# A change to a kernel

A Trainium2 kernel in raw Bass. Each change is traced through the code before it is run; then its result is given, and at the end why.

## The inputs

From the reference program:

~~~python
D_MODEL = 1024
BATCH = 1
SEQ = 256
DEPTH = 2
GRID_W = 64
CTX_LEN = 256
NORM_EPS = 1e-6
MLA_HEADS = 8
MLA_Q_RANK = 256
MLA_KV_RANK = 128
MLA_NOPE = 64
MLA_ROPE = 32
MLA_V = 64
MLA_WIDTH = MLA_HEADS * MLA_V
ROPE_BASE = 10000.0
Q_BLOCK = 128
POOL_WINDOWS = (2, 4, 8, 16)
POOL_WIDTH = 512
POOL_GROUP = POOL_WIDTH // len(POOL_WINDOWS)
GLA_HEADS = 4
GLA_DK = 64
GLA_DV = 128
GLA_KW = GLA_HEADS * GLA_DK
GLA_WIDTH = GLA_HEADS * GLA_DV
GLA_GATE_RANK = 16
GLA_TAU = 16.0
GLA_CHUNK = 64
N_BRANCH = 3
IN_NAMES = ('mla_q', 'mla_kv', 'mla_kr', 'mla_gate', 'pool_x', 'pool_gate',
            'gla_q', 'gla_k', 'gla_v', 'gla_af', 'gla_ab', 'gla_gate', 'merge')
IN_SIZES = (MLA_Q_RANK, MLA_KV_RANK, MLA_ROPE, MLA_WIDTH, POOL_WIDTH, POOL_WIDTH,
            GLA_KW, GLA_KW, GLA_WIDTH, GLA_GATE_RANK, GLA_GATE_RANK, GLA_WIDTH, N_BRANCH * D_MODEL)
D_IN = sum(IN_SIZES)
CHUNK = 64
N_LEFT_CHUNKS = 8
BAND = (N_LEFT_CHUNKS + 1) * CHUNK
HEAD_DIM = 64
def setup_inputs(seed=0):
    out = dict(first_inputs(seed))
    for name, value in second_inputs(seed + 1).items():
        if name != "x":
            out[name + "_2"] = value
    return out
def setup_inputs(seed=0):
    import zlib
    import numpy as np
    out = dict(_drawn_inputs(seed))
    spreads = {}
    factors = {'mla_q_norm': 8.0,
     'mla_kv_norm': 3.703,
     'gla_af_b': 3.636,
     'gla_ab_b': 3.651,
     'rg_b_a_2': 54.526,
     'rg_b_i_2': 27.386}
    for name, (base, spread) in spreads.items():
        noise = np.random.default_rng([zlib.crc32(name.encode()), seed]).standard_normal(out[name].shape)
        drawn = base * np.exp(spread * noise) if base else spread * noise
        out[name] = jnp.asarray(drawn.astype(out[name].dtype))
    for name, factor in factors.items():
        out[name] = (out[name] * factor).astype(out[name].dtype)
    return out
~~~

## The kernel

This version passes the check below. Parts that the changes do not touch are left out, as marked.

~~~python
import itertools
import math
import concourse.bass as bass
from concourse import mybir
from contextlib import ExitStack
P = 128
D = 1024
KT = D // P
SEQ, CTX = 256, 256
TOK = CTX + SEQ
DEPTH = 2
QR, KVR = 256, 128
# ... lines 13 to 15 left out
NCH = TOK // GCH
# ... lines 17 to 22 left out
HALF = 8 * P
LINE = 64
PLAN = {}
def plan():
    at = 0
    for l in range(DEPTH):
        for name, n in (("mod", 12), ("win", 12), ("gv", 2), ("merge", 18), ("wout", 4)):
# ... lines 30 to 41 left out
    at = 0
# ... lines 43 to 57 left out
def mla_units(l):
    return [(h + e, qb, CTX if qb < 2 else TOK) for h in range(0, HEADS, 2) for qb in range(0 if l == 0 else 2, 4) for e in range(2)]
b2_units = [(h, qb, SEQ) for h in range(HEADS) for qb in range(2)]
FIRST = (0, 1, 6, 7)
PROJECTED = (((0, 0, "q"), (1, 0, "k"), (3, 1, "q")), ((0, 0, "q"), (0, 0, "k"), (1, 1, "q")))
ROWS_AT = {}
MOD_START, MOD_FIRST, MOD_ALL = 8, 16, 24
MOD_SET = (0, 1, 2, 5, 3, 4)
def mod_step(p):
    return (p - MOD_START) * 3
def mod_halves(p):
    s, rows_ = MOD_SET[p // 4], p % 4
    at = [4 * quarter + rows_ for quarter in (2 * s, 2 * s + 1)]
# ... lines 71 to 74 left out
ROWS_AT.update({mod_step(p): p // 4 for p in range(MOD_START, MOD_FIRST) if p % 4 == 3})
POOLED_AT = ({21: 0, 23: 1, 25: 2, 26: 3}, {8: 0, 9: 1, 10: 2, 11: 3})
LOGITS_AT = (27, 12)
def steps_of(l):
# ... lines 79 to 81 left out
    for i, item in enumerate(blocks):
        place[i * len(place) // len(blocks)].append(item)
    if l == 0:
        for p in range(MOD_START, MOD_FIRST):
            place[mod_step(p) + 2].append(("m", p))
    return place
def stream():
    order, at = [], {}
    def group(name, plan, first, count):
        at[name] = len(order)
        order.extend(range(2 * plan + first, 2 * plan + first + count))
    def mod_pair(p):
        at["m", 0, p] = len(order)
        order.extend(mod_halves(p) if p >= MOD_START else first_halves(p))
    for p in range(MOD_START):
        mod_pair(p)
    for l in range(DEPTH):
        win = PLAN["win", l]
        for b in FIRST:
# ... lines 101 to 114 left out
        group(("wout", l), PLAN["wout", l], 0, 8)
        if l == 0:
            for p in range(MOD_FIRST, MOD_ALL):
                mod_pair(p)
    group("stick_qk", PLAN["attn_qk"], 8, 8)
    group("stick_v", PLAN["attn_v"], 4, 4)
    group("rel_qk", PLAN["attn_qk"], 0, 8)
    group("rel_v", PLAN["attn_v"], 0, 4)
    group("attn_out", PLAN["attn_out"], 0, 8)
    group("gate_up0", PLAN["gate_up0"], 0, 44)
    group("down0", PLAN["down0"], 0, 22)
    group("rg_x", PLAN["rg_in"], 8, 8)
    group("rg_a0", PLAN["rg_ai"], 0, 1)
    group("rg_i0", PLAN["rg_ai"], 2, 1)
    group("rg_gate", PLAN["rg_in"], 0, 3)
    group("rg_a1", PLAN["rg_ai"], 1, 1)
    group("rg_i1", PLAN["rg_ai"], 3, 1)
    group("rg_gate2", PLAN["rg_in"], 3, 5)
    group("rg_out", PLAN["rg_out"], 0, 8)
    group("gate_up1", PLAN["gate_up1"], 0, 44)
    group("down1", PLAN["down1"], 0, 22)
    return order, at
STREAM, AT = stream()
WHOLE = {AT["m", 0, p] + c for p in range(MOD_ALL) for c in range(2)}
SPLITS = list(itertools.accumulate(int(k not in WHOLE) for k in range(HALVES)))
def ahead(k, count):
    while k < HALVES - 1 and count:
        k += 1
        count -= k not in WHOLE
    return k
def asked_for():
    order, held = [], []
    for k in range(AT["z", 0, FIRST[-1]] + 1, HALVES):
        if k in WHOLE and k < AT["merge", 0]:
            held.append([k, 2])
            continue
        order.append(k)
        for item in held:
            item[1] -= 1
        order += [j for j, left in held if not left]
        held = [item for item in held if item[1]]
    return order
BLOCK2 = AT["stick_qk"]
# ... lines 158 to 163 stand in the diff
        return [13, 15, 14, 16]
    if k < 12:
        return [0, 1, 2, 3, 5, 14, 16]
    if k < AT["z", 0, FIRST[0]]:
        return [0, 1, 2, 3, 5]
    if k < AT["g", 0, 0]:
        return [4, 6, 7, 17]
    if k in WHOLE and k < AT["merge", 0]:
        return [25, 26]
    if k < AT["merge", 0] + END:
        return [0, 1, 2, 3]
    if k < AT["wout", 0] + 8:
        return [0, 1, 2, 3, 7, 17]
    if k < AT["m", 0, MOD_FIRST + 4]:
# ... lines 178 to 197 stand in the diff
          (32, DOWN_LATE, AT["down0"]), (33, DOWN_LATE, AT["down0"]),
          (9, BLOCK2, AT["wout", 1] + 3), (11, LATE, AT["wout", 1] + 8), (12, LATE, AT["wout", 1] + 8))
def slots():
# ... lines 201 to 209 stand in the diff
SLOT, NTH, BEFORE = slots()
LEAD = 7
CHUNKS = ((0, 1), (1, 2), (2, 4), (4, 6), (6, 8))
RING = (0, 1, 2, 3, 6, 7)
FILL = (0, 1, 2)
FILLED = ((3, 0), (1, 1), (1, 1), (1, 1), (2, 1))
PARTS = (2, 2, 1, 1)
DOWN = (4, 5, 2, 3, 6, 7, 0, 1)
TAIL = 3
OLD = 3
RG_MORE = 5
RG_HI = (11, 11, 12, 13, 14, 15, 16, 16)
RG_LO = (11, 11, 11, 11, 11, 12, 13, 14)
def down_more(u):
    return min(5, u // 3)
def rg_gate_of(j):
    return AT["rg_gate"] + j if j < 3 else AT["rg_gate2"] + j - 3
def program(nc, x_t, wstream, small, vecs, consts, rel, consts2, out_t):
    f32 = mybir.dt.float32
    f32r = mybir.dt.float32r
    ALU = mybir.AluOpType
    ACT = mybir.ActivationFunctionType
    AX = mybir.AxisListType.X
    CT, XT, AT_ = slice(0, CTX), slice(CTX, TOK), slice(0, TOK)
    LN_EXP, EXP_TANH = "natural_log_exp_and_others", "exp_and_others"
    with ExitStack() as ctx:
        base = (nc.sbuf_base + 2 * LINE - 1) // (2 * LINE) * 2 * LINE
        KB_ = 1024
        def sb(name, at, *shape, dt=f32):
# ... lines 239 to 246 stand in the diff
            at += (4 * math.prod(shape) + 63) // 64 * 64
            return t
        V, C = held("V", NVEC), held("C", NCONST)
        MOD, AMOD, GPOST = held("MOD", DEPTH * 3 * KT, 2), held("AMOD", DEPTH * KT, 2), held("GPOST", DEPTH * KT, 2)
# ... lines 251 to 269 stand in the diff
        M0 = sb("M0", even(32), KT, TOK)
        SQ = sb("SQ", even(56), KT, TOK)
        PA0, PB0 = sb("PA0", even(72), 2, TOK), sb("PB0", even(76), TOK)
        RA, RB = sb("RA", even(129), TOK), sb("RB", even(131), TOK)
        CV = [sb(f"CV{i}", a, KT, 32) for i, a in enumerate((even(109), even(133), even(138)))]
        MROW = [sb(f"MROW{i}", a, 512) for i, a in enumerate((even(103), even(78)))]
        SQ3 = sb("SQ3", even(121), 3, TOK)
        WIDE = [TOK, SEQ]
        ZG = [sb(f"ZG{l}", (even, kb)[l](32), 12, w) for l, w in enumerate(WIDE)]
        YL = [sb(f"YL{l}", (even, kb)[l](32), 12, w, dt=f32r) for l, w in enumerate(WIDE)]
        YH = [sb(f"YH{l}", (even(133), kb(134))[l], 4, w, dt=f32r) for l, w in enumerate(WIDE)]
        Z = sb("Z", even(56), 12, TOK)
        VG = sb("VG", even(80), 4, 512)
        SW = sb("SW", even(88), SW_MORE + NSW)
        VM = sb("VM", even(142), 4, 512)
        QB, KB = sb("QB", even(109), 4, TOK), sb("KB", even(117), 4, TOK)
        PR, PT = sb("PR", even(105), 2, 512), sb("PT", even(125), 4, 512)
        ROPET = sb("ROPET", even(151) + 64, SEQ)
# ... lines 288 to 307 stand in the diff
        TT_ = sb("TT", aS, 4, TW)
        RR_ = sb("RR", aS + 6 * KB_, 2, TW)
        PT2 = sb("PT2", aS + 12 * KB_, 2, TW)
        Z2 = sb("Z2", aA, 16, SEQ)
        BT = sb("BT", aA + 16 * KB_, HEADS, TW)
        SNR = sb("SNR", aA + 28 * KB_, TW, dt=f32r)
        IDR = sb("IDR", aA + 28 * KB_ + 1536, P, dt=f32r)
        RST = sb("RST", aA + 30 * KB_, TW)
        VA = sb("VA", aA + 32 * KB_, 2, 512)
        VS = sb("VS", aA + 36 * KB_, 2, 512)
        AH = sb("AH", aA + 40 * KB_, KT, SEQ, dt=f32r)
        AL = sb("AL", aA + 48 * KB_, KT, SEQ, dt=f32r)
        HH = sb("HH", aA, FB, SEQ, dt=f32r)
        HL = sb("HL", aA + 22 * KB_, FB, SEQ, dt=f32r)
        T1 = sb("T1", aS, 2, SEQ)
# ... lines 323 to 330 stand in the diff
        CL = sb("CL", aA + 24 * KB_, KT, SEQ, dt=f32r)
        RG = sb("RG", aA + 32 * KB_, KT, SEQ)
        DEC = sb("DEC", aA + 40 * KB_, KT, SEQ)
        MUL = sb("MUL", aA + 48 * KB_, KT, SEQ)
        IG = sb("IG", aS, KT, SEQ)
        GT = sb("GT", aS + 8 * KB_, KT, SEQ)
        BANK = [ctx.enter_context(nc.psum_tensor(f"B{i}", [P, 512], f32)) for i in range(8)]
        S = BANK[4:6]
        def raw_of(k):
            return RAW[SLOT[k]][:, :]
        def hi_of(k):
            return WH[SLOT[k]][:, :]
        def lo_of(k):
            return WL[SLOT[k]][:, :]
        ones = C[:, C_ONES:C_ONES + 256]
        ident = C[:, C_ID:C_ID + P]
        rows_r = slice(KR, KR + ROPE)
        cos, sin = C[rows_r, C_COS:C_COS + SEQ], C[rows_r, C_SIN:C_SIN + SEQ]
        rows_t = slice(QKD, P)
        sin_t = C[rows_t, C_SIN:C_SIN + SEQ]
        strict_neg, causal_neg = X[:, 2:4, CT], X[:, 4:6, CT]
        def c_rep(t):
            return t[:, :, :].rearrange("p k (r c) -> p k r c", c=2)
        def c_pairs():
            return V[:, VEC["c"]:VEC["c"] + 2 * KT].rearrange("p (k c) -> p k c", c=2).unsqueeze(2).to_broadcast([P, KT, 16, 2])
        def vec(name, i):
            return V[:, VEC[name] + i:VEC[name] + i + 1]
        def tokens(l, b):
            return AT_ if l == 0 or b < 4 else XT
        def query_tokens(l):
            return AT_ if l == 0 else XT
        def unit_of(u):
            return u % 2, u // 2
        raw_in = [sem(f"raw_in{i}") for i in range(NSLOT)]
        hi_ready, lo_ready, halves_done = sem("hi_ready"), sem("lo_ready"), sem("halves_done")
        v_in, c_in, const_in, small_in, bias_in, out_done = (
            sem("v_in"), sem("c_in"), sem("const_in"), sem("small_in"), sem("bias_in"), sem("out_done"))
        x_in = [sem(f"x_in{i}") for i in range(KT // 2)]
        bank_free = [sem(f"bank_free{i}") for i in range(8)]
        dve_step, act_step, pool_step = sem("dve_step"), sem("act_step"), sem("pool_step")
        cv_ready, select_ready, sel_ready, shift_ready = sem("cv_ready"), sem("select_ready"), sem("sel_ready"), sem("shift_ready")
        sq_added = sem("sq_added")
# ... lines 373 to 377 left out
        gate_t, pool_done, pm_ready, lg_mm, sp_ready = sem("gate_t"), sem("pool_done"), sem("pm_ready"), sem("lg_mm"), sem("sp_ready")
        expo_ready, exp_ready, kd_ready, kdt_mm = sem("expo_ready"), sem("exp_ready"), sem("kd_ready"), sem("kdt_mm")
        att_mm, st_mm, go_ready = sem("att_mm"), sem("st_mm"), sem("go_ready")
        og_ready, og_sum, og_rstd, ygla_ready = sem("og_ready"), sem("og_sum"), sem("og_rstd"), sem("ygla_ready")
        yh_ready, y_ready = sem("yh_ready"), sem("y_ready")
        mg_step, mg_ready, x_mid = sem("mg_step"), sem("mg_ready"), sem("x_mid")
        silu_ready, hraw_ready, hh_ready, hl_ready = sem("silu_ready"), sem("hraw_ready"), sem("hh_ready"), sem("hl_ready")
        msq_ready, xsq_ready, acc_ready, sum_ready = sem("msq_ready"), sem("xsq_ready"), sem("acc_ready"), sem("sum_ready")
        xsq_added = sem("xsq_added")
        r1_ready, r2_ready, r2t_ready = sem("r1_ready"), sem("r2_ready"), sem("r2t_ready")
        old_hi, old_lo, old_done, more_hi, more_lo = sem("old_hi"), sem("old_lo"), sem("old_done"), sem("more_hi"), sem("more_lo")
        mr_step, x_new, nh_ready, nl_ready = sem("mr_step"), sem("x_new"), sem("nh_ready"), sem("nl_ready")
        score_ready, w_soft, p_ready, max_ready, e_ready, a_turned, a_done, ah_ready = (
            sem("score_ready"), sem("w_soft"), sem("p_ready"), sem("max_ready"), sem("e_ready"), sem("a_turned"), sem("a_done"), sem("ah_ready"))
        bt_ready, down_ready = sem("bt_ready"), sem("down_ready")
        pad_ready, wide_ready = sem("pad_ready"), sem("wide_ready")
        tap_ready, conv_ready, conv_hi, conv_lo = sem("tap_ready"), sem("conv_ready"), sem("conv_hi"), sem("conv_lo")
        in_gate, rg_gate, rate_ready = sem("in_gate"), sem("rg_gate"), sem("rate_ready")
        dec_ready, sq_dec, mul_ready, mult_ready, gelu_ready, y_raw, y_hi, y_lo = (
            sem("dec_ready"), sem("sq_dec"), sem("mul_ready"), sem("mult_ready"), sem("gelu_ready"), sem("y_raw"), sem("y_hi"), sem("y_lo"))
        block = ctx.enter_context(nc.Block())
        class Count:
            def __init__(self):
                self.n = {}
            def next(self, s, k=1):
                self.n[s.name] = self.n.get(s.name, 0) + k
                return self.n[s.name]
            def at(self, s):
                return self.n.get(s.name, 0)
        class Banks:
            def __init__(self):
                self.n = [0] * 8
                self.turn = 0
            def take(self, b):
                self.n[b] += 1
                return self.n[b]
            def ring(self, ring):
                self.turn += 1
                return ring[(self.turn - 1) % len(ring)]
        where, proj_at, second = {}, {}, []
        @block.sync
        def _(sp):
# ... lines 420 to 426 stand in the diff
                        sp.wait_ge(halves_done, BEFORE[k])
# ... lines 428 to 434 stand in the diff
            for i, arrived in enumerate(x_in):
                sp.dma_start(X[:, 2 * i:2 * i + 2, :], x_t[:, 2 * i:2 * i + 2, :]).then_inc(arrived, 16)
            for p in range(2):
                first_pair(p)
            for k in range(z0, z0 + 4):
                half(k)
            for p in range(2, MOD_START):
                first_pair(p)
            sp.dma_start(C[:, C_MASK:], consts[:, C_MASK:]).then_inc(const_in, 16)
            for k in asked_for():
                half(k)
            for c, (k0, k1) in enumerate(CHUNKS):
                sp.wait_ge(x_new, 4 * len(CHUNKS) + c + 1)
                sp.dma_start(out_t[:, k0:k1, :], X[:, k0:k1, XT]).then_inc(out_done, 16)
            sp.wait_ge(out_done, 16 * len(CHUNKS))
        @block.gpsimd
        def _(pool):
            n = Count()
            p = nc.gpsimd
            def link(ins):
                ins.then_inc(pool_step, 1)
                pool.wait_ge(pool_step, n.next(pool_step))
            def sum_blocks(ready, src, pa, pb, blocks, ready_of):
                for b in range(4, blocks + 1, 2):
                    pool.wait_ge(ready, n.at(ready) + ready_of(b))
                    if b == 4:
                        link(p.tensor_tensor(pa[:, :, :], src[:, 0:2, :], src[:, 2:4, :], ALU.add))
                    else:
                        link(p.tensor_tensor(pa[:, :, :], pa[:, :, :], src[:, b - 2:b, :], ALU.add))
                p.tensor_tensor(pb[:, :], pa[:, 0, :], pa[:, 1, :], ALU.add).then_inc(acc_ready, 1)
            def post_sum(blocks):
                sum_blocks(msq_ready, SQ2, PA, PB_, blocks, lambda b: b)
                n.next(msq_ready, KT)
            def hidden(i):
                for f in range(FB):
                    j = FB * i + f + 1
                    raw = HRAW[:, f % 3, :]
                    pool.wait_ge(hraw_ready, j)
                    p.tensor_copy(HH[:, f, :], raw).then_inc(hh_ready, 1)
                    pool.wait_ge(hh_ready, j)
                    p.tensor_tensor(HL[:, f, :], raw, HH[:, f, :].bitcast(f32), ALU.subtract).then_inc(hl_ready, 1)
            pool.wait_ge(halves_done, AT["z", 0, FIRST[0]])
# ... lines 477 to 494 left out
            pool.wait_ge(halves_done, AT["m", 0, MOD_FIRST + 7])
            small_weights(1)
            padding(1)
            pool.wait_ge(halves_done, AT["wout", 1] + 3)
            rel_q = rel.rearrange("p (h q) t -> p h q t", q=2)
            pool.dma_start(X[:, 0:6, CT], consts2).then_inc(bias_in, 16)
# ... lines 501 to 508 left out
            post_sum(4)
        @block.tensor
        def _(pe):
            n = Count()
            banks = Banks()
            mm = nc.tensor.matmul
            def take(b, *key):
                count = banks.take(b)
                if count > 1:
                    pe.wait_ge(bank_free[b], count - 1)
                if key:
                    where[key] = (b, count)
                return BANK[b]
            def taken_out(*key):
                b, count = where[key]
                pe.wait_ge(bank_free[b], count)
            def product(out, pairs):
                for i, (w, x) in enumerate(pairs):
                    last = mm(out, w, x, start=i == 0, stop=i == len(pairs) - 1)
                return last
            def keep_busy(out, count):
                for _ in range(count):
                    mm(out[:, 0:P], ident, ident, start=True, stop=True)
            def product3(out, k, terms):
                passes = [(w, a) for t, xh, xl in terms for w, a in ((hi_of(k), xh), (hi_of(k), xl), (lo_of(k), xh))
                          for w in [w[:, t * P:(t + 1) * P]]]
                return product(out, passes)
            def some_columns(k0, outs, xh, xl, kts, lower):
                for i, kt in enumerate(kts):
                    yield kt
                    cols = slice(kt * P, (kt + 1) * P)
                    for h, out in enumerate(outs):
                        if i == 0:
                            pe.wait_ge(lo_ready, SPLITS[k0 + h])
                        mm(out, hi_of(k0 + h)[:, cols], xh(kt, h), start=i == 0, stop=False)
                        mm(out, lo_of(k0 + h)[:, cols], xh(kt, h), start=False, stop=False)
                    lower(kt)
                    for h, out in enumerate(outs):
                        last = mm(out, hi_of(k0 + h)[:, cols], xl(kt, h), start=False, stop=i == KT - 1)
                        if i == KT - 1:
                            last.then_inc(halves_done, 1)
# ... lines 550 to 556 stand in the diff
                        last = mm(bank[at:at + 32, :], cv[:, 2 * (p % 4) + j, :], raw_of(k + c)[:, j * 512:(j + 1) * 512],
                                  start=p % 4 == 0, stop=p % 4 == 3, tile_position=(0, at))
                last.then_inc(halves_done, 2)
# ... lines 560 to 566 stand in the diff
                        last = mm(bank[at:at + 32, 0:256], CV[0][:, 4 * (p % 2) + j, :], raw_of(k + c)[:, j * 256:(j + 1) * 256],
                                  start=p % 2 == 0 and j < 2, stop=p % 2 == 1 and j >= 2, tile_position=(0, at))
                last.then_inc(halves_done, 2)
            def mod_turn(bank, rows, blocks=4):
                for m in range(blocks):
                    last = mm(bank[:, 4 * m:4 * m + 4], rows[:, m * P:(m + 1) * P], SELT[:, :], start=True, stop=True)
                return last
            def residual_sum(l):
                bank = take(5, "rs", l)
                if l == 0:
                    n.next(sq_ready, KT // 2)
                    pe.wait_ge(sq_added, 1)
                    mm(bank[:, :], ones[:, 0:P], SQ[:, 0, :], start=True, stop=True).then_inc(sq_sum, 1)
                    return
                rows = take(7, "m", 5)
                for p in range(MOD_FIRST + 4, MOD_ALL):
                    mod_pair(p, rows, CV[2])
                    if p == MOD_ALL - 2:
                        late_turn(4, 4)
                for k in range(KT):
                    if k == 4:
                        late_turn(5, 6)
                    if k % 2 == 0:
                        pe.wait_ge(sq_ready, n.next(sq_ready))
                    last = mm(bank[:, :], ones[:, 0:P], SQ[:, k, :], start=k == 0, stop=k == KT - 1)
                last.then_inc(sq_sum, 1)
            def late_turn(s, b):
                bank = take(b, "turn", s)
                taken_out("m", s)
                mod_turn(bank, MROW[1]).then_inc(sel_ready, 1)
            def post_sum_part(bank, w, pb, sq, first):
                pe.wait_ge(acc_ready, n.next(acc_ready))
                mm(bank[:, 0:w], ones[:, 0:P], pb[:, :], start=True, stop=False)
                for m in range(first, KT - 1):
                    pe.wait_ge(msq_ready, n.at(msq_ready) + m + 1)
                    mm(bank[:, 0:w], ones[:, 0:P], sq[:, m, :], start=False, stop=False)
            def post_sum_end(bank, w, sq):
                pe.wait_ge(msq_ready, n.next(msq_ready, KT))
                mm(bank[:, 0:w], ones[:, 0:P], sq[:, KT - 1, :], start=False, stop=True).then_inc(sum_ready, 1)
            def column(k, out, xh, xl):
                pe.wait_ge(lo_ready, SPLITS[k])
                last = product3(out, k, [(kt, xh(kt), xl(kt)) for kt in range(KT)])
                last.then_inc(halves_done, 1)
            def column_before_sums(k, out, xh, xl, old):
# ... lines 611 to 613 left out
                post_sum_part(sums, SEQ, PB_, SQ2, 6)
                post_sum_end(sums, SEQ, SQ2)
# ... lines 616 to 626 left out
            def first_block(l):
                t, w = query_tokens(l), WIDE[l]
# ... lines 629 to 652 left out
                for i, b in enumerate(FIRST):
                    ts = tokens(l, b)
                    outs.append(take(i, "z", l, b)[:, 0:ts.stop - ts.start])
                keep_busy(outs[0], (9, 12)[l])
                def first_rows(kt, hs):
                    x = [(XH[l][:, kt, tokens(l, FIRST[h])], XL[l][:, kt, tokens(l, FIRST[h])]) for h in hs]
                    ks = [AT["z", l, FIRST[h]] for h in hs]
# ... lines 660 to 799 left out
                for u in range(-2, last_u + 1):
# ... lines 801 to 805 left out
                    for kind, i in place[u + 2]:
                        if kind == "m":
                            if i == MOD_START:
# ... lines 809 to 868 left out
                def attended(u):
# ... lines 870 to 875 left out
                    for c in range(first, NCH):
# ... lines 877 to 879 left out
                        for e in range(2):
                            r = slice(e * GDK, (e + 1) * GDK)
                            last = mm(outs[e][:, (c - first) * GCH:(c - first + 1) * GCH], ST[r, step, :], QE[r, c * GCH:(c + 1) * GCH],
# ... lines 883 to 914 left out
                k0 = AT["wout", l]
# ... lines 916 to 919 left out
                pb, sq = (PB0, SQ) if l == 0 else (PB_, SQ2)
# ... lines 921 to 923 left out
                if l == 0:
                    pe.wait_ge(cv_ready, 3)
                    bank = take(6, "m", 4)
                    for p in range(MOD_FIRST, MOD_FIRST + 4):
# ... lines 928 to 943 left out
            def added_part(i):
                k = AT[f"gate_up{i}"]
                out = take(banks.ring(RING))
                for kt in range(KT):
                    cols = slice(kt * P, (kt + 1) * P)
                    pe.wait_ge(more_hi, KT * i + kt + 1)
                    mm(out[:, 0:SEQ], hi_of(k)[:, cols], MH[i][:, kt, :], start=kt == 0, stop=False)
                    mm(out[:, 0:SEQ], lo_of(k)[:, cols], MH[i][:, kt, :], start=False, stop=False)
                    pe.wait_ge(more_lo, KT * i + kt + 1)
                    last = mm(out[:, 0:SEQ], hi_of(k)[:, cols], ML[i][:, kt, :], start=False, stop=kt == KT - 1)
# ... lines 954 to 977 left out
            def ffn(i):
# ... lines 979 to 999 left out
                for m in range(KT):
                    if m == KT - 1:
                        sums = take(4)
                        post_sum_part(sums, SEQ, PB_, SQ2, 4)
# ... lines 1004 to 1010 left out
                post_sum_end(sums, SEQ, SQ2)
# ... lines 1012 to 1128 left out
                    last.then_inc(halves_done, 1)
                mixed(AT["rg_a0"], 0)
                mixed(AT["rg_i0"], 0)
                for j in range(3):
                    gate(j)
                mixed(AT["rg_a1"], 1)
                mixed(AT["rg_i1"], 1)
                for j in range(3, KT):
                    gate(j)
                k0 = AT["rg_out"]
                outs = [take(banks.ring(RING))[:, 0:SEQ] for _ in range(3)]
                for kt in some_columns(k0, outs, lambda kt, h: CH[:, kt, :], lambda kt, h: CL[:, kt, :], range(KT),
                                       lambda kt: pe.wait_ge(y_lo, 1 + kt // 2)):
                    if kt == KT // 2:
                        keep_busy(BANK[4], 9)
                    pe.wait_ge(y_hi, 1 + kt // 2)
                for i in range(3, 7):
                    column(k0 + i, take(banks.ring(RING))[:, 0:SEQ], lambda kt: CH[:, kt, :], lambda kt: CL[:, kt, :])
                column_before_sums(k0 + 7, take(banks.ring(RING))[:, 0:SEQ], lambda kt: CH[:, kt, :], lambda kt: CL[:, kt, :],
                                   lambda: old_part(1, range(OLD)))
            for l in range(DEPTH):
                first_block(l)
            banks.turn = 0
            second.extend(banks.n)
            second[4] -= 1
            attention()
            ffn(0)
            recurrence()
            ffn(1)
        @block.scalar
        def _(act):
            n = Count()
            banks = Banks()
            split = [0]
            A = nc.scalar.activation
            def tables(name):
                nc.scalar.preload_act_table_set(name)
            def link(ins):
                ins.then_inc(act_step, 1)
                act.wait_ge(act_step, n.next(act_step))
            def hi_upto(k):
                while split[0] <= min(k, HALVES - 1):
# ... lines 1171 to 1177 stand in the diff
                act.wait_ge(bank_free[b], count)
            def free(*key):
                return bank_free[where[key][0]]
            def root(key, src, out, scale, ready):
                b, count = where[key]
                A(out, src, ACT.Ln, bias=EPS, scale=scale).then_inc(bank_free[b], 1)
                act.wait_ge(bank_free[b], count)
                A(out, out, ACT.Exp, scale=-0.5).then_inc(ready, 1)
            def bank_of(*key):
                return BANK[where[key][0]]
            def more(l, f):
                return (2 if l == 1 and f > 1 else 0) + max(0, min(2, f - END + 1))
            EPS = V[:, NVEC - 1:NVEC]
            act.wait_ge(v_in, 16)
            cv = V[:, VEC["c"]:VEC["c"] + 2 * KT]
            link(A(cv, cv, ACT.Silu))
            A(c_rep(CV[0]), c_pairs(), ACT.Copy).then_inc(cv_ready, 1)
            tables(LN_EXP)
            lam = V[:, VEC["lam"]:VEC["lam"] + KT]
            link(A(LT[:, 0, :], lam, ACT.Abs))
            link(A(LT[:, 0, :], LT[:, 0, :], ACT.Exp, scale=-1.0))
            A(LT[:, 0, :], LT[:, 0, :], ACT.Ln, bias=1.0).then_inc(soft_ready, 1)
            def late_rows(s):
                b, count = where["m", s]
                act.wait_ge(halves_done, AT["m", 0, 4 * s + 3] + 2)
                A(MROW[1][:, :], BANK[b][:, :], ACT.Copy).then_inc(bank_free[b], 1)
            def residual_root(l):
                act.wait_ge(sq_sum, l + 1)
                root(("rs", l), BANK[5][:, :], RA[:, :], 1.0 / D, rstd_ready)
            def first_block(l):
                t, w = query_tokens(l), WIDE[l]
                zg, yh, sg, mg = ZG[l], YH[l], SG[l], MG[l]
                lead = (4 if l == 0 else 5) - 2
                if l == 0:
                    for k in range(0, KT, 2):
                        act.wait_ge(x_in[k // 2], 16)
                        A(SQ[:, k:k + 2, :], X[:, k:k + 2, :], ACT.Square).then_inc(sq_ready, 1)
                    residual_root(0)
                    hi_upto(AT["z", 0, FIRST[1]])
                else:
                    for k in range(0, KT, 2):
                        act.wait_ge(x_mid, k // 2 + 1)
                        A(SQ[:, k:k + 2, :], X[:, k:k + 2, :], ACT.Square).then_inc(sq_ready, 1)
# ... lines 1221 to 1223 left out
                        else:
                            hi_upto(AT["z", 1, FIRST[0]] + k // 2 - (k > 0))
                    hi_upto(AT["z", 1, FIRST[-1]])
                    residual_root(1)
                for k in range(KT):
# ... lines 1229 to 1233 left out
                    if l == 0 and k < 2:
                        hi_upto(AT["z", 0, FIRST[2 + k]])
                hi_upto(AT["g", l, 0] + (3 if l == 0 else 1))
                for i, b in enumerate(FIRST):
# ... lines 1238 to 1263 left out
                A(KB[rows_r, :, :], Z[rows_r, Z_MISC, :].unsqueeze(1).to_broadcast([ROPE, 4, TOK]), ACT.Copy).then_inc(kr_copied, 1)
# ... lines 1265 to 1347 left out
                for f in range(32):
# ... lines 1349 to 1354 left out
                    hi_upto(k + lead + more(l, f))
# ... lines 1356 to 1389 left out
                lead += more(l, 32)
# ... lines 1391 to 1401 left out
                k0 = AT["wout", l]
# ... lines 1403 to 1424 left out
            def normed_block(m, b, gain):
                A(SQ2[:, m, :], BANK[b][:, 0:SEQ], ACT.Square).then_inc(msq_ready, 1)
                A(M[:, m, :], BANK[b][:, 0:SEQ], ACT.Copy, scale=gain(m)).then_inc(bank_free[b], 1)
            def old_upper(i, k):
                act.wait_ge(halves_done, AT["attn_out"] if i == 0 else AT["rg_out"])
                A(XH2[:, k, :], X[:, k, XT], ACT.Copy, scale=vec("ffnpre", KT * i + k)).then_inc(old_hi, 1)
            def added_upper(i, k, b):
                act.wait_ge(bank_free[b], banks.n[b])
                A(MH[i][:, k, :], M[:, k, :], ACT.Copy, scale=vec("ffnpre", KT * i + k)).then_inc(more_hi, 1)
# ... lines 1434 to 1450 left out
            def next_upper(gain, i=None):
                for c, (k0, k1) in enumerate(CHUNKS):
# ... lines 1453 to 1455 left out
                    for k in range(k0, k1):
                        A(XH2[:, k, :], X[:, k, XT], ACT.Copy, scale=gain(k)).then_inc(nh_ready, 1)
                    if k1 % 2 == 0:
                        A(SQ2[:, k1 - 2:k1, :], X[:, k1 - 2:k1, XT], ACT.Square).then_inc(xsq_ready, 1)
            def boundary(gain, k_next, scale=1.0 / D, more=0, i=None):
# ... lines 1461 to 1467 left out
                hi_upto(k_next + LEAD - 1 + more)
# ... lines 1469 to 1602 left out
            def recurrence():
                k0 = AT["rg_x"]
                boundary(lambda k: vec("mixpre", KT + k), k0, more=RG_MORE)
# ... lines 1606 to 1624 left out
                def mixed():
                    for m in range(4):
                        b = banks.ring(RING)
                        take(b)
                        mixed_banks.append(b)
                        mixed_free.append((b, banks.n[b]))
# ... lines 1631 to 1725 left out
        def _(dve):
# ... lines 1727 to 1735 left out
            def lo_upto(k):
                while split[0] <= min(k, HALVES - 1):
                    h = split[0]
                    split[0] += 1
                    if h not in WHOLE:
                        dve.wait_ge(hi_ready, SPLITS[h])
                        v.tensor_tensor(lo_of(h), raw_of(h), hi_of(h).bitcast(f32), ALU.subtract).then_inc(lo_ready, 1)
# ... lines 1743 to 1749 left out
            def more(l, f):
# ... lines 1751 to 1795 left out
            def scaled(l, k):
                for e, s in enumerate((CT, XT)):
                    v.scalar_tensor_tensor(out=XN[:, k, s], in0=X[:, k, s], scalar=AMOD[:, KT * l + k, e:e + 1], in1=RA[:, s],
# ... lines 1799 to 1805 left out
            def first_block(l):
                t, w = query_tokens(l), WIDE[l]
                zg, yh, yl, sg, mg = ZG[l], YH[l], YL[l], SG[l], MG[l]
                lead = (4 if l == 0 else 5) - 2
                if l == 0:
# ... lines 1811 to 1824 left out
                    lo_upto(AT["z", 0, FIRST[0]])
# ... lines 1826 to 1828 left out
                    lo_upto(AT["z", 0, FIRST[1]])
                    lowered(0, 0)
                    scaled(0, 1)
                    lo_upto(AT["z", 0, FIRST[2]])
                    lowered(0, 1)
                    lo_upto(AT["z", 0, FIRST[3]])
# ... lines 1835 to 1842 left out
                else:
                    lo_upto(AT["z", 1, FIRST[1]])
# ... lines 1845 to 1850 left out
                    lo_upto(AT["z", 1, FIRST[2]])
                    wait(rstd_ready)
                    scaled(1, 0)
                    lo_upto(AT["z", 1, FIRST[3]])
# ... lines 1855 to 2036 left out
                def states(u):
# ... lines 2038 to 2041 left out
                    link(v.tensor_copy(ST[:, 0, :], bank[:, 0:P]))
                    for step in range(1, 3):
                        c = order[d][step]
                        end = c * GCH + (GCH - 1 if d == 0 else 0)
                        last = v.scalar_tensor_tensor(out=ST[:, step, :], in0=ST[:, step - 1, :], scalar=LG[:, r, end:end + 1],
# ... lines 2047 to 2067 left out
                        v.scalar_tensor_tensor(out=(sg if b else mg)[:, m, :], in0=sg[:, m, :], scalar=1.0, in1=bank_of("P", l, b, m)[:, 0:w],
                                               op0=ALU.add, op1=ALU.mult).then_inc(free("P", l, b, m), 1)
# ... lines 2070 to 2083 left out
                for f in range(32):
# ... lines 2085 to 2091 left out
                    lo_upto(k0 + f + lead + more(l, f))
# ... lines 2093 to 2103 left out
                lead += more(l, 32)
# ... lines 2105 to 2111 left out
                k0 = AT["wout", l]
                if l == 0:
                    lo_upto(k0 + 7)
                    wait(r1_ready)
                    def scaled_out(c):
                        r = slice(2 * c, 2 * c + 2)
                        v.tensor_tensor(M0[:, r, :], M0[:, r, :], RB[:, :].unsqueeze(1).to_broadcast([P, 2, TOK]), ALU.mult).then_inc(mr_step, 1)
                        n.next(mr_step)
                    scaled_out(0)
                    for c in range(4):
# ... lines 2122 to 2125 left out
                        v.tensor_tensor(X[:, r, :], X[:, r, :], M0[:, r, :], ALU.add).then_inc(x_mid, 1)
# ... lines 2127 to 2131 left out
            def boundary(gain, i=None):
# ... lines 2133 to 2135 left out
                def scaled(c):
                    k0, k1 = CHUNKS[c]
                    v.tensor_tensor(M[:, k0:k1, :], M[:, k0:k1, :], R1[:, :].unsqueeze(1).to_broadcast([P, k1 - k0, SEQ]),
                                    ALU.mult).then_inc(mr_step, 1)
                    n.next(mr_step)
                def added(c):
                    k0, k1 = CHUNKS[c]
                    dve.wait_ge(mr_step, m0 + c + 1)
                    v.tensor_tensor(X[:, k0:k1, XT], X[:, k0:k1, XT], M[:, k0:k1, :], ALU.add).then_inc(x_new, 1)
                def lower_parts(c):
                    for k in range(*CHUNKS[c]):
                        wait(nh_ready)
                        v.scalar_tensor_tensor(out=XL2[:, k, :], in0=X[:, k, XT], scalar=gain(k), in1=XH2[:, k, :].bitcast(f32),
# ... lines 2149 to 2156 left out
                if gain:
# ... lines 2158 to 2161 left out
                    link(v.tensor_tensor(SQ2[:, 0:4, :], SQ2[:, 0:4, :], SQ2[:, 4:8, :], ALU.add))
                    link(v.tensor_tensor(SQ2[:, 0:2, :], SQ2[:, 0:2, :], SQ2[:, 2:4, :], ALU.add))
                    v.tensor_tensor(PB_[:, :], SQ2[:, 0, :], SQ2[:, 1, :], ALU.add).then_inc(xsq_added, 1)
                return first
            def old_lower(i, ks):
                for k in ks:
                    wait(old_hi)
                    v.scalar_tensor_tensor(out=XL2[:, k, :], in0=X[:, k, XT], scalar=vec("ffnpre", KT * i + k),
                                           in1=XH2[:, k, :].bitcast(f32), op0=ALU.mult, op1=ALU.subtract).then_inc(old_lo, 1)
            def added_lower(i, k0):
                for m in range(KT):
                    wait(more_hi)
                    v.scalar_tensor_tensor(out=ML[i][:, m, :], in0=M[:, m, :], scalar=vec("ffnpre", KT * i + m),
                                           in1=MH[i][:, m, :].bitcast(f32), op0=ALU.mult, op1=ALU.subtract).then_inc(more_lo, 1)
                    if m < KT - 1:
                        lo_upto(k0 + m + LEAD)
            def first_of_sum(i):
                k0 = AT[f"gate_up{i}"]
                bank, b = take(5), banks.ring(RING)
                more = take(b)
                dve.wait_ge(halves_done, k0 + 1)
                link(v.tensor_tensor(T1[:, 0, :], more[:, 0:SEQ], R1[:, :], ALU.mult))
# ... lines 2184 to 2188 left out
            def first_evictions(k_next, more=0):
                lo_upto(k_next + LEAD - 1 + more)
# ... lines 2191 to 2463 left out
def kernel(**inputs):
# ... lines 2465 to 2468 left out
    ws = np.empty((HALVES, P, HALF), np.float32)
    def put(at, x):
        ws[2 * at:2 * (at + len(x))] = x.reshape(len(x), P, 2, HALF).transpose(0, 2, 1, 3).reshape(-1, P, HALF)
# ... lines 2472 to 2479 left out
    for l in range(DEPTH):
# ... lines 2481 to 2490 left out
        put(PLAN["wout", l], cols(a["w_out"][l]))
# ... lines 2492 to 2511 left out
    def column(name, x, at=0):
# ... lines 2513 to 2530 left out
    arrays = {
        "x_t": np.ascontiguousarray(tokens.reshape(TOK, KT, P).transpose(2, 1, 0)),
        "wstream": ws, "small": small, "vecs": vecs, "consts": consts,
# ... lines 2534 to 2542 left out
~~~

## The check

Each version is built for the chip and then run in the instruction-level simulator with its race detector on. The run must end, and the outputs must be finite and agree with the reference within bounds. A version can fail by a data race, a semaphore race, a deadlock, NaN or inf, wrong values, a read of memory that it has not written, or a refusal by the build. The simulator fills memory that was never written with NaN and refuses most reads of bytes that still belong to an earlier tile. The race detector takes semaphore waits and drains, with what follows from them, as order. Queue order serves between TensorE's matmuls and transposes, except in the row-tile case below; on another engine it does not order a compute instruction's write after an earlier compute instruction's read, whatever the distance. It also counts as data races, when nothing orders them, two engines on one PSUM bank and 32-partition quadrant, reads included; two matmuls from different row tiles of one tiling mode into one bank and quadrant; and two Pool instructions in which different Q7 cores both read or both write the same 16 partitions, the cores being counted from each operand's start partition. A wait on an engine's compute instruction covers its earlier compute instructions. Most reads of SBUF or PSUM bytes last written under another tensor's name are refused, padding included.

## Change 1, to the kernel above

~~~diff
--- before.py
+++ after.py
@@ -158,6 +158,7 @@
 LATE = BLOCK2 + 5
 HIDDEN, DOWN_LATE = 5, AT["down0"] + 9
 NSLOT = 38
+ARRIVAL = [*range(NSLOT), 13, 14, 15, 16]
 END, MORE = 28, 5
 def free_slots(k):
     if k < 4:
@@ -178,20 +179,23 @@
         return [18, 19, 20, 21, 22, 23, 24, 25]
     if k < AT["m", 0, MOD_FIRST + 6] + 1:
         return [34, 35, 36, 8, 37]
+    if k < AT["z", 1, FIRST[0]]:
+        return [0, 1, 2, 3, 7, 17]
     if k < AT["g", 1, 0]:
-        return [0, 1, 2, 3, 7, 17]
+        return [38, 39, 40, 41, 7, 17]
     if k < AT["merge", 1] + MORE:
-        return [0, 1, 2, 3, 8]
+        return [38, 39, 40, 41, 8]
     if k < AT["merge", 1] + END + 3:
-        return [0, 1, 2, 3, 8, 27, 28]
+        return [38, 39, 40, 41, 8, 27, 28]
     if k < BLOCK2:
-        return [0, 1, 2, 3, 8, 10, 17, 27, 28]
+        return [38, 39, 40, 41, 8, 10, 17, 27, 28]
     more = [29, 30, 31] if AT["rg_x"] <= k < AT["rg_a0"] else [32, 33] if DOWN_LATE <= k < AT["rg_x"] else []
-    return [0, 1, 2, 3, 8, 9, 10] + ([11, 12] if k >= LATE else []) + more
+    return [38, 39, 40, 41, 8, 9, 10] + ([11, 12] if k >= LATE else []) + more
 OPENED = ((7, AT["merge", 0] + END, AT["merge", 0] + 25), (17, AT["merge", 0] + END, AT["merge", 0] + 25),
           (25, AT["g", 0, 0], AT["g", 0, 0]), (26, AT["g", 0, 0], AT["g", 0, 0]),
           *((s, AT["wout", 0] + 8, AT["wout", 0] + 1) for s in range(18, 26)), (8, AT["m", 0, MOD_FIRST + 4], AT["wout", 0] + 3),
-          *((s, AT["m", 0, MOD_FIRST + 4], AT["wout", 0] + 3) for s in range(34, 38)), (8, AT["g", 1, 0], AT["z", 1, FIRST[0]]),
+          *((s, AT["m", 0, MOD_FIRST + 4], AT["wout", 0] + 3) for s in range(34, 38)),
+          *((s, AT["z", 1, FIRST[0]], AT["wout", 0] + 8) for s in range(38, 42)), (8, AT["g", 1, 0], AT["z", 1, FIRST[0]]),
           (27, AT["merge", 1] + MORE, AT["merge", 1] + 1), (28, AT["merge", 1] + MORE, AT["merge", 1] + 1),
           (10, AT["merge", 1] + END + 3, AT["merge", 1] + 25), (17, AT["merge", 1] + END + 3, AT["merge", 1] + 25),
           (29, AT["rg_x"], AT["down0"] + HIDDEN), (30, AT["rg_x"], AT["down0"] + HIDDEN), (31, AT["rg_x"], AT["attn_out"] + 8),
@@ -201,9 +205,9 @@
     slot, nth, before, last, uses = [], [], [], {}, {}
     for k in range(HALVES):
         s = min(free_slots(k), key=lambda s: last.get(s, -1))
-        uses[s] = uses.get(s, 0) + (2 if k < 2 * MOD_START else 1)
+        uses[ARRIVAL[s]] = uses.get(ARRIVAL[s], 0) + (2 if k < 2 * MOD_START else 1)
         slot.append(s)
-        nth.append(uses[s])
+        nth.append(uses[ARRIVAL[s]])
         before.append(max([last.get(s, -1) + 1] + [count for s_, first, count in OPENED if s_ == s and k >= first]))
         last[s] = k
     return slot, nth, before
@@ -239,8 +243,9 @@
             return nc.alloc_sbuf_tensor_at(name, [P, *shape], dt, offset=base + int(at))
         def sem(name):
             return ctx.enter_context(nc.semaphore(name))
-        X = sb("X", 32 * KB_, KT, TOK)
-        at = 48 * KB_
+        PAIR = 2 * LINE
+        X = sb("X", 32 * KB_ + PAIR, KT, TOK)
+        at = 48 * KB_ + PAIR
         def held(name, *shape):
             nonlocal at
             t = sb(name, at, *shape)
@@ -251,19 +256,21 @@
         PLAM, LT, STAT = held("PLAM", KT), held("LT", 2, KT), held("STAT", 2, 8)
         small_ = held("SMALL", 8)
         SELT, R2C = small_[:, 0:4], small_[:, 4:6]
-        o = at + (-LINE - at) % KB_
+        o = at + (PAIR - LINE - at) % KB_
         def kb(n):
-            return o + n * KB_
+            return o + n * KB_ + (2 * PAIR if n >= 56 else 0)
         def even(n):
             return kb(n) + LINE
-        SLOT_AT = [8 * KB_ * i for i in range(4)] + [even(113), even(121), even(133), even(141), even(48), even(134) + 2 * LINE,
-                                                   even(142) + 2 * LINE, even(16), even(24), even(0), even(8), even(16), even(24),
+        SLOT_AT = [PAIR + 8 * KB_ * i for i in range(4)] + [even(113), even(121), even(133), even(141), even(48) + PAIR, even(134) + 2 * PAIR,
+                                                   even(142) + 4 * PAIR, even(16), even(20), even(0), even(8), even(16), even(24),
                                                    even(80), *(even(103 + 4 * i) for i in range(7)), even(134), even(138),
-                                                   even(109), even(125), even(62), even(70), even(126) + 2 * LINE, even(0), even(8),
-                                                   even(88), even(92), even(96), even(52)]
+                                                   even(109), even(125) + PAIR, even(62), even(70), even(126) + PAIR, even(0), even(8),
+                                                   even(88), even(92), even(96), even(52) + PAIR, *(4 * KB_ * i for i in range(4))]
+        HIGH_AT = {8: even(52) + 2 * PAIR, 9: even(138) + 3 * PAIR, 10: even(146) + 5 * PAIR, 11: even(24) + PAIR, 12: even(28) + PAIR,
+                   27: even(113) + PAIR, 28: even(129) + 2 * PAIR, **{38 + i: 16 * KB_ + PAIR + 4 * KB_ * i for i in range(4)}}
         RAW = [sb(f"RAW{i}", a, HALF) for i, a in enumerate(SLOT_AT)]
         WL = [sb(f"WL{i}", a, HALF, dt=f32r) for i, a in enumerate(SLOT_AT)]
-        WH = [sb(f"WH{i}", a + 4 * KB_, HALF, dt=f32r) for i, a in enumerate(SLOT_AT)]
+        WH = [sb(f"WH{i}", HIGH_AT[i] if i in HIGH_AT else a + 4 * KB_, HALF, dt=f32r) for i, a in enumerate(SLOT_AT)]
         XH = [sb(f"XH{l}", at, KT, TOK, dt=f32r) for l, at in enumerate((even(0), kb(0)))]
         XL = [sb(f"XL{l}", at, KT, TOK, dt=f32r) for l, at in enumerate((even(16), kb(16)))]
         XN = sb("XN", even(32), KT, TOK)
@@ -288,20 +295,20 @@
         CS = sb("CS", even(150), SEQ + 2 * PADW)
         DF = sb("DF", even(151) + 64, SEQ)
         MG = [sb(f"MG{l}", even(101), KT, w) for l, w in enumerate(WIDE)]
-        SG = [sb(f"SG{l}", even(117), KT, w) for l, w in enumerate(WIDE)]
+        SG = [sb(f"SG{l}", even(117) + l * PAIR, KT, w) for l, w in enumerate(WIDE)]
         EX, EM = sb("EX", even(88), 4, TOK), sb("EM", even(96), TOK)
         E1 = sb("E1", even(56), TOK)
         QE, KDT = sb("QE", even(68), TOK), sb("KDT", even(70), 3, P)
         GA = sb("GA", even(141), 2, NCH, P)
         QT_, KT_, KD = sb("QT", even(145), TOK), sb("KTL", even(147), TOK), sb("KD", even(149), TOK)
-        ST = sb("ST", even(151), 3, P)
+        ST = sb("ST", even(98), 3, P)
         LG = Z[:, Z_POOL:Z_POOL + 4, :]
-        M = sb("M", even(32), KT, SEQ)
-        SQ2 = sb("SQ2", even(40), KT, SEQ)
+        M = sb("M", even(32) + PAIR, KT, SEQ)
+        SQ2 = sb("SQ2", even(40) + PAIR, KT, SEQ)
         PA = sb("PA", even(56), 2, SEQ)
         PB_ = sb("PB", even(58), SEQ)
         R1, R2, R2Q = sb("R1", even(59), SEQ), sb("R2", even(60), SEQ), sb("R2Q", even(61), SEQ)
-        aS, aA = even(62), even(78) + LINE
+        aS, aA = even(62), even(78) + PAIR + LINE
         XH2 = sb("XH2", kb(0), KT, SEQ, dt=f32r)
         XL2 = sb("XL2", kb(8), KT, SEQ, dt=f32r)
         TW = 384
@@ -323,8 +330,8 @@
         SIL = sb("SIL", aS + 2 * KB_, 2, SEQ)
         U1 = sb("U1", aS + 4 * KB_, 2, SEQ)
         HRAW = sb("HRAW", aS + 6 * KB_, 3, SEQ)
-        MH = [sb(f"MH{i}", at, KT, SEQ, dt=f32r) for i, at in enumerate((aS + LINE, aA + 32 * KB_))]
-        ML = [sb(f"ML{i}", at, KT, SEQ, dt=f32r) for i, at in enumerate((aS + LINE + 8 * KB_, aA + 40 * KB_))]
+        MH = [sb(f"MH{i}", at, KT, SEQ, dt=f32r) for i, at in enumerate((aS + PAIR + LINE, aA + 32 * KB_))]
+        ML = [sb(f"ML{i}", at, KT, SEQ, dt=f32r) for i, at in enumerate((aS + PAIR + LINE + 8 * KB_, aA + 40 * KB_))]
         XR = sb("XR", aA, KT, SEQ)
         XC = sb("XC", aA + 8 * KB_, KT, SEQ)
         CH = sb("CH", aA + 16 * KB_, KT, SEQ, dt=f32r)
@@ -420,7 +427,7 @@
             def half(k):
                 if BEFORE[k]:
                     sp.wait_ge(halves_done, BEFORE[k])
-                sp.dma_start(raw_of(k), wstream[STREAM[k]]).then_inc(raw_in[SLOT[k]], 16)
+                sp.dma_start(raw_of(k), wstream[STREAM[k]]).then_inc(raw_in[ARRIVAL[SLOT[k]]], 16)
             def first_pair(p):
                 for k in range(2 * p, 2 * p + 2):
                     if BEFORE[k]:
@@ -428,7 +435,7 @@
                     at, col = STREAM[k]
                     for h in range(2):
                         sp.dma_start(raw_of(k).rearrange("p (h j n) -> p h j n", h=2, j=2)[:, h],
-                                     wstream[at + h].rearrange("p (j n) -> p j n", j=2)[:, :, col:col + 256]).then_inc(raw_in[SLOT[k]], 16)
+                                     wstream[at + h].rearrange("p (j n) -> p j n", j=2)[:, :, col:col + 256]).then_inc(raw_in[ARRIVAL[SLOT[k]]], 16)
             z0 = AT["z", 0, FIRST[0]]
             sp.dma_start(V[:, :], vecs).then_inc(v_in, 16)
             sp.dma_start(C[:, 0:C_MASK], consts[:, 0:C_MASK]).then_inc(c_in, 16)
@@ -550,7 +557,7 @@
             def mod_pair(p, bank, cv):
                 k = AT["m", 0, p]
                 for h in range(k, k + 2):
-                    pe.wait_ge(raw_in[SLOT[h]], 16 * NTH[h])
+                    pe.wait_ge(raw_in[ARRIVAL[SLOT[h]]], 16 * NTH[h])
                 for j in range(2):
                     for c in range(2):
                         at = 32 * (2 * c + j)
@@ -560,7 +567,7 @@
             def first_pair(p, bank):
                 k = AT["m", 0, p]
                 for h in range(k, k + 2):
-                    pe.wait_ge(raw_in[SLOT[h]], 16 * NTH[h])
+                    pe.wait_ge(raw_in[ARRIVAL[SLOT[h]]], 16 * NTH[h])
                 for j in range(4):
                     for c in range(2):
                         at = 32 * (2 * c + j % 2)
@@ -1171,7 +1178,7 @@
                     h = split[0]
                     split[0] += 1
                     if h not in WHOLE:
-                        act.wait_ge(raw_in[SLOT[h]], 16 * NTH[h])
+                        act.wait_ge(raw_in[ARRIVAL[SLOT[h]]], 16 * NTH[h])
                         A(hi_of(h), raw_of(h), ACT.Copy).then_inc(hi_ready, 1)
             def taken_out(*key):
                 b, count = where[key]
~~~

### Trace

1. The diff in order.
- `ARRIVAL` maps new slots 38 to 41 onto semaphores `raw_in[13..16]`.
- `free_slots` gives 38 to 41 in place of 0 to 3 from `AT["z", 1, FIRST[0]]` on.
- `OPENED` opens them at `halves_done >= AT["wout", 0] + 8`.
- `slots()` counts uses per arrival semaphore.
- `X`, `at`, `o`, `kb` shift by `PAIR` = 128 B, and by 256 B more from 56 KiB up.
- `SLOT_AT` and `HIGH_AT` give new places, with upper parts apart from raw parts for 8 to 12, 27, 28, 38 to 41.
- `SG[1]`, `ST`, `M`, `SQ2`, `aA`, `MH`, `ML` move.
- SP, PE and ACT index `raw_in` through `ARRIVAL`.

2. Arrival semaphores. Do old slots 13 to 16 and new slots 38 to 41 mix increments? k = 0..3 take 13, 15, 14, 16 and k = 9, 10 take 14, 16 again, all in the first pairs (two increments of 16 each, hence `2 if k < 2 * MOD_START`). The printed lists do not return to 13 to 16 later. PE consumed those before slot 38 opens, and each reuse of a slot waits for `last + 1`. `NTH` continues the same total. The Trainium skill's DMA page warns that two DMAs in flight must not share one semaphore; here each earlier one is waited for before the next is issued. Closed.

3. Low addresses, relative to `base`. Slot i of 0 to 3: RAW at 128 + 8192i, WH 4096 higher; slot 3 ends at 32896 = 32 KiB + 128, where `X` begins. Slots 38 to 41: RAW at 0, 4096, 8192, 12288; WH at 16512, 20608, 24704, 28800, the last ending at 32896. So RAW38 to RAW41 lie over slots 0 and 1, WH38 is exactly RAW2, WH39 is WH2, WH40 is exactly RAW3, WH41 is WH3. The question is who still uses slots 0 to 3 at the change-over.

4. Slots by hand. k = 4..8 take 0, 1, 2, 3, 5; k = 9, 10 take 14, 16; k = 11 takes 0; k = 12..15 take 1, 2, 3, 5. The four first z halves, k = 16..19, take 4, 6, 7, 17. After that the unsplit ones use 25, 26 and the rest rotate 0, 1, 2, 3, starting at 0. The `PLAN` sizes give win 24 halves and gv 4, less the 4 first: 24 before merge (the stream lines between are left out, so this is from the plan sizes). With merge+0..27 that makes 52, a multiple of 4. Then merge+28, +29 take 7, 17; +30..33 take 0, 1, 2, 3; +34, +35 take 7, 17. wout+0..7 take 0, 1, 2, 3, 7, 17, 0, 1.

5. The sixteen modulation halves follow at wout+8. The first 8 take 18 to 25. The next 5 (wout+16..20) take 34, 35, 36, 8, 37 in some order. The remaining three, wout+21, 22, 23, still have the list `[0, 1, 2, 3, 7, 17]`: least recent are 2 (wout+2), 3 (wout+3), 7 (wout+4). So the second half of pair 22 lies in RAW2, the first half of pair 23 in RAW3. Their DMAs wait only for wout+3 and wout+4.

6. Change-over. z1+0..3 take 38, 39, 40, 41, all with `last` = -1, so `BEFORE` is the opened count wout+8. Are RAW38 to RAW41 free then? Slots 0 and 1 were last used by wout+6 and wout+7, both counted by wout+8. The DMA destinations are free: closed for this rotation.

7. Are the upper parts free? ACT runs `act.wait_ge(raw_in[ARRIVAL[SLOT[h]]], 16 * NTH[h])` and then `A(hi_of(h), raw_of(h), ACT.Copy)`. For h = z1+0 this writes WH38, bytes 16512 to 20607, which are RAW2. The wait covers the DMA of z1+0, which in turn followed `halves_done >= wout+8`. PE reads RAW2 in `mod_pair(22, ...)` inside `residual_sum(1)`, which raises `halves_done` to wout+22 afterwards. Nothing in ACT's wait reaches wout+22. The DMA of wout+21 into RAW2 is waited for only by PE through `raw_in[2]`.

8. Does another ACT wait order it? In layer 1's `first_block` ACT waits `x_mid` 1, squares, then the `else` arm runs `hi_upto(AT["z", 1, FIRST[0]] + k // 2 - (k > 0))`. The `(k > 0)` term has a purpose only if k = 0 takes this arm, so WH38 is written right after `x_mid` 1. `x_mid` comes from DVE's `X += M0`, whose printed waits are `r1_ready` and `mr_step`, from layer 0's output sums. Pairs 20 to 23 feed sets 3 and 4 through bank 7 and are not input to that sum. `late_rows(4)` waits for pair 19 only; `late_rows(5)` waits for pair 23, but its place, in the left-out ACT lines, can at most come in another arm. By then WH38 has been written. On the printed lines the order is missing.

9. Did the earlier version have this order? There slot 2's next weight came at z1+3 with `BEFORE` = wout+22, and its upper part was in its own slot, so the DMA wait protected raw and upper alike. The new slots keep a wait for their raw bytes only. Any of RAW0 to RAW3 lies under 38 to 41, under either a DMA destination or an upper part.

10. WH40 (z1+2) over RAW3 has the same form, though it comes at k = 6 and `late_rows(5)` may precede it. That one stays open and is not needed.

11. Other moves, briefly. RAW8 at even(48)+128 ends at even(52)+128, where RAW37 begins; WH8 at even(52)+256 ends at even(56), as `kb` adds 256 there: it fits. WH37 would cross into even(56), but wout+16..20 are in `WHOLE` and get no upper part. Slots 11 and 12: RAW at even(16) and even(20), WH at even(24)+128 and even(28)+128, no overlap. `ST` at even(98), 1536 B, sits after `EM` (ends even(98)) and before `MG` at even(101); the slot 36 raw over it opens at wout+3.

12. Weighing: the semaphore sharing holds. The first fault met is ACT's write of WH38 against PE's read of RAW2 for pair 22, with no wait between. The forecast is a data race; the remaining doubt is the left-out ACT and DVE lines.

Verdict before the run: it fails with a data race (chance of passing: 22 in 100).

### Result

The version failed with a data race.

~~~text
RaceCondition: Single-core race (core 0)
WRITE(WH38_181) without proper synchronization with prior op READ(RAW2_61) which is PE instruction #2347, but this WRITE is only synchronized with PE instructions through #2337.
Prior Instruction I-4217 :  PE Matmult out=[dt.float32@B7_set+32768:[[512, 32], [1, 512]]] in=[dt.float32@RAW2_61_set:[[1024, 128], [1, 512]], dt.float32@CV2_198_set+128:[[256, 128], [1, 32]]] start_tensor_calc=False stop_tensor_calc=False tile_size=(128, 32) tile_position=(0, 64) 
Current Instruction I-12871 : ACT Activation wait:S[raw_in13]>=48 out=[dt.float32r@WH38_181_set:[[1024, 128], [1, 1024]]] in=[dt.float32@RAW38_97_set:[[1024, 128], [1, 1024]], 0, 1, 0] func=ActivationFunctionType.Copy  update:S[hi_ready]++1
~~~

## Trying a fix

Steps 7 and 8 found this fault: the ACT write of WH38, ordered with PE only through #2337, meets PE read #2347 of RAW2 (bank B7). A repair has to make each new slot's DMA wait for its upper part's old bytes: pair 22 for WH38, pair 23 for WH40, which step 10 left open.

~~~diff
--- before.py
+++ after.py
@@ -196,5 +196,5 @@
           *((s, AT["wout", 0] + 8, AT["wout", 0] + 1) for s in range(18, 26)), (8, AT["m", 0, MOD_FIRST + 4], AT["wout", 0] + 3),
           *((s, AT["m", 0, MOD_FIRST + 4], AT["wout", 0] + 3) for s in range(34, 38)),
-          *((s, AT["z", 1, FIRST[0]], AT["wout", 0] + 8) for s in range(38, 42)), (8, AT["g", 1, 0], AT["z", 1, FIRST[0]]),
+          *((s, AT["z", 1, FIRST[0]], AT["m", 0, MOD_ALL - 1] + (0 if s < 40 else 2)) for s in range(38, 42)), (8, AT["g", 1, 0], AT["z", 1, FIRST[0]]),
           (27, AT["merge", 1] + MORE, AT["merge", 1] + 1), (28, AT["merge", 1] + MORE, AT["merge", 1] + 1),
           (10, AT["merge", 1] + END + 3, AT["merge", 1] + 25), (17, AT["merge", 1] + END + 3, AT["merge", 1] + 25),
~~~

Slots 38 and 39 now open at wout+22, after pair 22, and 40 and 41 at wout+24, after pair 23; ACT's arrival waits inherit both. The new risk is a deadlock: `late_turn(4, 4)` before pair 23 needs ACT's `late_rows(4)`. Opening 38 at wout+22 does not wait for pair 23, and z1+2 is split only at k = 6. Left-out ACT lines and later moves that the first fault hid remain the doubt. Chance of passing: 77 in 100.

The patched version passed the check.

The run confirms the cause; the patched version was not run on a chip. The patch cures the fault: the DMAs of z1+0 and z1+2 now follow pairs 22 and 23. It gives up their overlap with those pairs. The half for 40 and 41 was not tested alone. WH39 and WH41 needed no later count. What the forecast says of `late_rows(4)` and k = 6 rests partly on left-out lines. The try's "has to" is too strict: a wait by ACT for the same count before its copy would order the write as well. Keeping the late halves out of slots 0 to 3 in `free_slots` is another place to mend; out of 2 and 3 alone is not enough, since one of the three halves would then take slot 0, which lies under RAW38 and RAW39.

## Why change 1 failed

The rule comes from code and message: overlapping bytes under different slot numbers need an order of their own, by a wait or by what follows from one, because `BEFORE` follows the uses of a slot number and for a new slot yields only its `OPENED` count. Before the change slot 2 kept raw and upper parts together, and its next use, z1+3, waited for wout+22.

A chip can be harmed: the architecture page says that engines run in parallel and that unsynced access to the same memory is a real hazard. If ACT writes after the DMA of wout+21 has landed and before the matmul's read, the matmul reads wrong weights. How often this happens was not measured.

The trace in hindsight. The forecast was right, with the real cause. Steps 5 and 7 decided it: `CV2_198_set+128`, taken as elements, is index 4, so pair 22, and position (0, 64) is c = 1.
Step 2 is false in "each earlier one is waited for before the next is issued": `first_pair` issues two DMAs on one semaphore back to back. The wait for the full 32 makes that harmless.
Step 8 is false in "Pairs 20 to 23 feed sets 3 and 4": `MOD_SET[5]` is 4, so set 4 only; pairs 16 to 19 feed set 3 through bank 6.
Steps 4 and 8 rested partly on left-out lines; the result confirms slot 2 and the missing order. Step 10's doubt about WH40 over RAW3 is not settled for the failing version; the patched version orders it by a wait for wout+24.

To carry over. When a change lays new ring slots over old ones, above all where it separates a slot's raw and upper parts, check the last reads and writes of every old slot under each part against the wait before that part's first write, since counts kept per slot number miss the overlap.
